# A change to a kernel

A Trainium2 kernel in Tile. Each change is traced through the code before it is run; then its result is given, and at the end why.

## The inputs

From the reference program:

~~~python
D_MODEL = 1024
BATCH = 1
SEQ = 256
DEPTH = 2
EPS = 1e-6
M_HEADS = 4
M_DH = D_MODEL // 8
M_W = M_HEADS * M_DH
M_CHUNK = 128
CONV_K = 4
B_HEADS = 8
B_DH = D_MODEL // 16
B_W = B_HEADS * B_DH
MOBA_BLOCK = 256
MOBA_TOPK = 3
MOBA_QCHUNK = 64
C_HEADS = 8
C_DH = D_MODEL // 16
C_VDH = 2 * C_DH
C_W = C_HEADS * C_VDH
C_QBLOCK = 128
PEER_HEADS = 8
PEER_NKEYS = 128
PEER_N = PEER_NKEYS * PEER_NKEYS
PEER_DK = 256
PEER_TOPK = 16
PEER_TOK_CHUNK = 128
IN_EVEN = 4 * M_W + 2 * M_HEADS + 3 * B_W
MIX_EVEN = M_W + B_W
IN_ODD = 4 * C_HEADS * C_DH + C_HEADS * C_VDH
N_EVEN = (DEPTH + 1) // 2
N_ODD = DEPTH // 2
kernel_name = 'hybrid_mlstm_moba_diffattn_peer_block'
_drawn_inputs = setup_inputs
def setup_inputs(seed: int = 0) -> dict:
    key = jax.random.key(seed)
    ks = jax.random.split(key, 24)
    f32 = jnp.float32
    D = D_MODEL
    def nrm(k, shape, sc):
        return jax.random.normal(k, shape, f32) * sc
    return {
        'x': nrm(ks[0], (BATCH, SEQ, D), 1.0),
        'c': nrm(ks[1], (BATCH, D), 1.0),
        'ada_w': nrm(ks[2], (DEPTH, D, 6 * D), 0.5 * D ** -0.5),
        'ada_b': nrm(ks[3], (DEPTH, 6 * D), 0.01),
        'norm_mix_g': 1.0 + nrm(ks[4], (DEPTH, D), 0.02),
        'norm_ffn_g': 1.0 + nrm(ks[5], (DEPTH, D), 0.02),
        'ev_w_in': nrm(ks[6], (N_EVEN, D, IN_EVEN), D ** -0.5),
        'ev_conv_w': nrm(ks[7], (N_EVEN, CONV_K, 2 * M_W), CONV_K ** -0.5),
        'ev_igate_b': -1.0 + nrm(ks[8], (N_EVEN, M_HEADS), 0.1),
        'ev_fgate_b': jnp.linspace(3.0, 6.0, M_HEADS, dtype=f32) + nrm(ks[9], (N_EVEN, M_HEADS), 0.1),
        'ev_mnorm_g': 1.0 + nrm(ks[10], (N_EVEN, M_HEADS, M_DH), 0.02),
        'ev_qn_g': 1.0 + nrm(ks[11], (N_EVEN, B_DH), 0.02),
        'ev_kn_g': 1.0 + nrm(ks[12], (N_EVEN, B_DH), 0.02),
        'ev_w_out': nrm(ks[13], (N_EVEN, MIX_EVEN, D), MIX_EVEN ** -0.5),
        'od_w_in': nrm(ks[14], (N_ODD, D, IN_ODD), D ** -0.5),
        'od_qn_g': 1.0 + nrm(ks[15], (N_ODD, C_DH), 0.02),
        'od_kn_g': 1.0 + nrm(ks[16], (N_ODD, C_DH), 0.02),
        'od_lam': nrm(ks[17], (N_ODD, 4, C_DH), 0.1),
        'od_onorm_g': 1.0 + nrm(ks[18], (N_ODD, C_VDH), 0.02),
        'od_w_out': nrm(ks[19], (N_ODD, C_W, D), C_W ** -0.5),
        'peer_wq': nrm(ks[20], (DEPTH, D, PEER_HEADS * PEER_DK), D ** -0.5),
        'peer_keys': nrm(ks[21], (DEPTH, 2, PEER_NKEYS, PEER_DK // 2), (PEER_DK // 2) ** -0.5),
        'peer_u': nrm(ks[22], (DEPTH, PEER_N, D), D ** -0.5),
        'peer_v': nrm(ks[23], (DEPTH, PEER_N, D), PEER_HEADS ** -0.5),
    }
def setup_inputs(seed=0):
    import zlib
    import numpy as np
    out = dict(_drawn_inputs(seed))
    spreads = {}
    factors = {'ada_b': 3.621,
     'norm_mix_g': 6.254,
     'norm_ffn_g': 4.589,
     'ev_igate_b': 8.0,
     'ev_mnorm_g': 8.0,
     'ev_qn_g': 8.0,
     'ev_kn_g': 8.0,
     'od_qn_g': 8.0,
     'od_kn_g': 8.0,
     'od_lam': 6.849,
     'od_onorm_g': 8.0}
    for name, (base, spread) in spreads.items():
        noise = np.random.default_rng([zlib.crc32(name.encode()), seed]).standard_normal(out[name].shape)
        drawn = base * np.exp(spread * noise) if base else spread * noise
        out[name] = jnp.asarray(drawn.astype(out[name].dtype))
    for name, factor in factors.items():
        out[name] = (out[name] * factor).astype(out[name].dtype)
    return out
~~~

## The kernel

This version passes the check below. Parts that the changes do not touch are left out, as marked.

~~~python
import math
from contextlib import ExitStack
from itertools import chain
import concourse.bass as bass
import concourse.tile as tile
from concourse import mybir
from concourse.masks import make_identity
F32 = mybir.dt.float32
F32R = mybir.dt.float32r
F16 = mybir.dt.float16
BF16 = mybir.dt.bfloat16
I32 = mybir.dt.int32
# ... lines 13 to 15 left out
AX = mybir.AxisListType
PSUM = bass.MemoryType.PSUM
P = 128
D = 1024
KD = D // P
T = 256
TT = T // P
EPS = 1e-6
NEG = -1e32
NEXP = 128
TOPK = 16
NH = 8
GSC = 32768.0
LAM_INIT = 0.8 - 0.6 * math.exp(-0.3)
DVE_QRY = 1.7
DVE_H = 1.35
# ... lines 32 to 44 stand in the diff
LATE_RING = 15
SIDE1_AT = 7
SIDE_M1 = (4, 3)
# ... lines 48 to 54 stand in the diff
    g_ffn = 112
    conv = 128
    mnorm = 160
    ev_qn = 164
    ev_kn = 165
    od_qn = 166
    od_kn = 167
    onorm = 168
    gate_b = 169
    lam = 170
    c = 174
    width = 182
class Prog:
    def __init__(self, ctx, tc, io, out, taps=None):
        self.ctx, self.tc, self.nc = ctx, tc, tc.nc
        self.io, self.out, self.taps = io, out, taps or {}
# ... lines 71 to 73 left out
    def setup(self):
        nc, tc, ctx = self.nc, self.tc, self.ctx
        self.const = const = ctx.enter_context(tc.tile_pool(name="const", bufs=1, reuse_waits="tile"))
        self.stream = ctx.enter_context(tc.tile_pool(name="stream", bufs=3, reuse_waits="tile"))
        self.raw_ring = self.stream_ring = (self.stream, 3)
        self.feed, self.ready, self.late = [], [], []
        self.tmp = ctx.enter_context(tc.tile_pool(name="tmp", bufs=2, reuse_waits="tile"))
        self.hp = ctx.enter_context(tc.tile_pool(name="hp", bufs=1, reuse_waits="tile"))
        self.ps = ctx.enter_context(tc.tile_pool(name="ps", bufs=2, space=PSUM))
        self.small = const.tile([P, Cols.width], F32, name="small")
        nc.sync.dma_start(self.small, self.io["small"])
        self.xT = const.tile([P, KD, T], F32, name="xT")
        nc.sync.dma_start(self.xT, self.io["xT"])
        self.ident = const.tile([P, P], F32, name="ident")
        make_identity(nc, self.ident)
        self.ones = const.tile([P, 1], F32, name="ones")
# ... lines 90 to 99 stand in the diff
        nc.vector.tensor_copy(self.iota, iota_i)
        self.iota4 = const.tile([P, P, G_TOK], F16, name="iota4")
        nc.vector.tensor_copy(self.iota4, self.iota.unsqueeze(2).to_broadcast([P, P, G_TOK]))
        self.zero = const.tile([P, 1], F16, name="zero")
        nc.vector.memset(self.zero, 0.0)
        self.mod = const.tile([P, 2, 48], F32, name="mod")
        self.gsc = const.tile([P, 2, 2, KD], F32, name="gsc")
        c = self.small[:, Cols.c:Cols.c + 8]
        cact = self.tmp.tile([P, KD], F32, tag="t8b", name="cact")
        e = self.tmp.tile([P, KD], F32, tag="t8", name="c_exp")
        nc.scalar.activation(e, c, AF.Exp, scale=-1.0)
# ... lines 111 to 113 left out
        self.crow = const.tile([P, D], F32, name="crow")
        for half in range(2):
            ps = self.psum("h")
            for k in range(4):
                kd = 4 * half + k
                nc.tensor.matmul(ps[:, k * P:(k + 1) * P], lhsT=cact[:, kd:kd + 1].to_broadcast([P, P]), rhs=self.ident,
                                 start=True, stop=True)
            self.last_crow = nc.vector.tensor_copy(self.crow[:, 512 * half:512 * half + 512], ps)
    def psum(self, tag):
        pool, bufs = (self.ps, 2) if tag in "hg" else (self.ps2, {"l": 2, "t": 2, "acc": 4}[tag])
        return pool.tile([P, 512], F32, tag=tag, name=f"ps_{tag}", bufs=bufs)
# ... lines 125 to 127 left out
        pool, bufs = self.raw_ring
# ... lines 129 to 131 left out
    def split(self, raw, late=None):
        nc = self.nc
        hi = self.stream.tile([P, 1024], F32R, tag="hi", name="hi")
        lo = self.stream.tile([P, 1024], F32R, tag="lo", name="lo")
        def high():
            nc.scalar.copy(hi, raw)
        def low():
            self.last_lo = nc.vector.tensor_tensor(out=lo, in0=raw, in1=hi.bitcast(F32), op=ALU.subtract)
        for part, kd in zip((high, low), late or (None, None)):
            if kd is None:
                part()
            else:
                self.late.append((kd, part))
        return hi, lo
    def wsplit(self, ap):
        return self.split(self.load(ap))
    def mm_col(self, pss, ws, act, kds=range(KD)):
# ... lines 149 to 151 left out
        for step in range(n + SKEW * (len(ws) - 1)):
            for i, (ps, (whi, wlo)) in enumerate(zip(pss, ws)):
# ... lines 154 to 160 left out
    def col_tiles(self, aps, act, tags, kds=range(KD), ws=None, rest=None):
        n = len(tags)
        ws = ws or [self.wsplit(a) for a in aps[:n]]
        pss = [self.psum(t)[:, :T] for t in tags]
        self.mm_col(pss, ws, act, kds)
        yield from enumerate(pss)
        for i, a in enumerate(aps[n:]):
            ps = self.psum(rest(n + i) if rest else "h")[:, :T]
            w = self.take(a)
            self.mm_col([ps], [w], act)
            yield n + i, ps
# ... lines 172 to 177 left out
    def first_tiles(self, aps, late):
        ring, self.raw_ring = self.raw_ring, self.stream_ring
        ws = []
        for a, when in zip(aps, late):
            if when == "stat":
                with self.tc.issue_after(self.last_sq.ins), self.tc.issue_after(self.last_add.ins):
                    ws.append(self.split(self.load(a)))
            elif when and when[0] is None:
                with self.tc.issue_after(self.last_sq.ins):
                    ws.append(self.split(self.load(a), when))
            else:
                ws.append(self.split(self.load(a), when))
        self.raw_ring = ring
        return ws
    def mm_row(self, pss, aps, act):
        nc = self.nc
        ahi, alo = act
        for w4 in range(4):
            whi, wlo = self.take(aps(w4))
            for k2 in range(2):
                kd = 2 * w4 + k2
                s = slice(k2 * 512, k2 * 512 + 512)
                for tt in range(TT):
                    t = slice(tt * P, (tt + 1) * P)
                    nc.tensor.matmul(pss[tt], lhsT=ahi[:, kd, t], rhs=whi[:, s], start=kd == 0, stop=False)
                    nc.tensor.matmul(pss[tt], lhsT=ahi[:, kd, t], rhs=wlo[:, s], start=False, stop=False)
                    nc.tensor.matmul(pss[tt], lhsT=alo[:, kd, t], rhs=whi[:, s], start=False, stop=kd == KD - 1)
            if w4 < 3:
                yield
# ... lines 207 to 219 left out
    def rsqrt(self, out, v):
        self.nc.gpsimd.tensor_tensor(out=out, in0=v, in1=self.mhalf[:, :v.shape[-1]], op=ALU.pow)
    def keep_warm(self, n):
        ps = self.psum("h")
# ... lines 224 to 226 left out
    def norm_stat(self, kd, warm=WARM):
# ... lines 228 to 232 left out
        sq = self.tmp.tile([P, T], F32, tag="nt", name="sq")
        self.last_sq = nc.scalar.activation(sq, self.xT[:, kd, :], AF.Square)
        if kd < KD - 1 or not warm[0]:
            self.last_add = nc.vector.tensor_add(self.sqsum, self.sqsum, sq)
        if kd == KD - 1:
            if warm[0]:
                self.keep_warm(warm[0])
            self.ssq = self.psum("g")
            self.sq_parts = (self.sqsum, sq) if warm[0] else (self.sqsum,)
            for i, part in enumerate(self.sq_parts):
                for tt in range(TT):
                    o = i * TT + tt
                    mm = nc.tensor.matmul(self.ssq[:, o:o + 1], lhsT=part[:, tt * P:(tt + 1) * P], rhs=self.ones,
# ... lines 246 to 249 left out
    def norm_rstd(self):
        nc = self.nc
        v = self.tmp.tile([P, TT], F32, tag="nv", name="nv")
        nc.vector.tensor_scalar(v, self.ssq[:, 0:TT], 1.0 / D, EPS, op0=ALU.mult, op1=ALU.add)
        if len(self.sq_parts) == 2:
            nc.vector.scalar_tensor_tensor(v, self.ssq[:, TT:2 * TT], 1.0 / D, v, op0=ALU.mult, op1=ALU.add)
        r = self.tmp.tile([P, TT], F32, tag="nr", name="nr")
        self.rsqrt(r, v)
        rb = self.psum("g")
        for tt in range(TT):
            nc.tensor.matmul(rb[:, tt * P:(tt + 1) * P], lhsT=r[:, tt:tt + 1].to_broadcast([P, P]), rhs=self.ident,
                             start=True, stop=True)
        return rb[:, :T]
    def norm_apply(self, layer, which, r, t, hhi, hlo, kds=range(KD)):
        nc = self.nc
        sh0 = 0 if which == 0 else 24
        for kd in kds:
            self.last_t = nc.vector.scalar_tensor_tensor(t[:, kd, :], self.xT[:, kd, :], self.gsc[:, layer, which, kd:kd + 1], r,
                                                         op0=ALU.mult, op1=ALU.mult)
            sh = self.mod[:, layer, sh0 + kd:sh0 + kd + 1]
            self.last_h = nc.scalar.activation(hhi[:, kd, :], t[:, kd, :], AF.Identity, bias=sh)
# ... lines 271 to 277 left out
    def norm_lo(self, layer, sh0, t, hhi, hlo, kd):
        self.nc.vector.scalar_tensor_tensor(hlo[:, kd, :], t[:, kd, :], self.mod[:, layer, sh0 + kd:sh0 + kd + 1],
                                            hhi[:, kd, :].bitcast(F32), op0=ALU.add, op1=ALU.subtract)
    def alibi(self, pool):
        nc = self.nc
        di = pool.tile([P, T], I32, tag="sm_p", name="dist_i", bufs=12)
        nc.gpsimd.iota(di, pattern=[[-1, T]], base=P, channel_multiplier=1)
        df = pool.tile([P, T], F32, name="dist_f")
        nc.vector.tensor_copy(df, di)
        nc.gpsimd.affine_select(df, df, pattern=[[-1, T]], base=P, channel_multiplier=1, compare_op=ALU.is_ge, fill=-NEG)
        return df, pool.tile([P, NH, T], F32, name="alibi")
    def alibi_head(self, bias, h):
        with self.tc.issue_after(self.last_z.ins):
# ... lines 291 to 334 stand in the diff
                                       st[:, 0:1])
        nc.vector.tensor_scalar_mul(st[:, 1:2], st[:, 0:1], -1.0)
        nc.scalar.activation(p[:, :n], p[:, :n], AF.Exp, bias=st[:, 1:2], accum_out=st[:, 2:3])
        nc.vector.reciprocal(st[:, 3:4], st[:, 2:3])
        return p, st[:, 3:4], n
    def transpose_p(self, pool, p0, p1):
        nc = self.nc
        ps = self.psum("t")
        nc.tensor.transpose(ps[:, 0:P], p0[:, 0:P], self.ident)
        nc.tensor.transpose(ps[:, P:2 * P], p1[:, 0:P], self.ident)
        nc.tensor.transpose(ps[:, 2 * P:3 * P], p1[:, P:2 * P], self.ident)
        pt = pool.tile([P, 3 * P], F32, tag="pT", name="pT", bufs=3)
        nc.scalar.copy(pt, ps[:, :3 * P])
        return pt
    def residual(self, layer, gate, w_out, act, kds):
        nc = self.nc
        for dt, ps in self.col_tiles([w_out[i] for i in range(KD)], act, ("h", "h", "l"), kds):
            g = self.mod[:, layer, gate + dt:gate + dt + 1]
# ... lines 353 to 360 stand in the diff
        yield
    def mixer0(self):
        nc, tc = self.nc, self.tc
        with ExitStack() as st:
            pool = st.enter_context(tc.tile_pool(name="mix0", bufs=1, reuse_waits="tile"))
            self.psum_phase(st, "psm0")
            h = self.hp.tile([P, 2, KD, T], F32R, tag="x", name="h")
            hhi, hlo = h[:, 0], h[:, 1]
            with tc.issue_after(self.last_crow.ins):
# ... lines 370 to 372 left out
            xn = pool.tile([P, KD, T], F32, tag="yhi", name="xn")
            for half in range(2):
                ks = slice(4 * half, 4 * half + 4)
                nc.vector.tensor_mul(xn[:, ks, :], self.xT[:, ks, :], r.unsqueeze(1).to_broadcast([P, 4, T]))
            ws = []
            for kd in range(KD):
                for _ in chain(self.ada(0, 1, (kd,)), self.ada(0, 0, (kd,))):
                    pass
                if kd in EARLY:
                    ws.append(self.wsplit(self.io["ev_in"][(12, 0, 1)[len(ws)]]))
                g, sh = self.gsc[:, 0, 0, kd:kd + 1], self.mod[:, 0, kd:kd + 1]
                t = self.tmp.tile([P, T], F32, tag="nt", name="ht")
                nc.scalar.activation(hhi[:, kd, :], xn[:, kd, :], AF.Identity, bias=sh, scale=g)
                nc.scalar.activation(t, xn[:, kd, :], AF.Identity, bias=sh, scale=g)
                nc.vector.tensor_tensor(out=hlo[:, kd, :], in0=t, in1=hhi[:, kd, :].bitcast(F32), op=ALU.subtract)
            h = (hhi, hlo)
            yhi = pool.tile([P, KD, T], F32R, tag="yhi", name="yhi")
            ylo = pool.tile([P, KD, T], F32R, name="ylo")
            w_in = self.io["ev_in"]
# ... lines 392 to 414 stand in the diff
                elif i < 9:
                    j = i - 1
                    cw = Cols.conv + 4 * j
                    z = qk[:, j, :]
                    nc.scalar.activation(z, ps, AF.Copy, scale=self.small[:, cw + 3:cw + 4])
# ... lines 420 to 440 stand in the diff
                if i == 8:
                    for j in range(8):
                        sg = pool.tile([P, T], F32, tag="z", name="sg", bufs=8)
                        nc.scalar.activation(sg, qk[:, j, :], AF.Sigmoid)
                        nc.vector.scalar_tensor_tensor(qk[:, j, :], sg, 1.0 if j < 4 else P ** -0.5, qk[:, j, :],
                                                       op0=ALU.mult, op1=ALU.mult)
                for _ in range(ROWS0.get(i, 0)):
                    next(row_steps)
                    nrow += 1
                    self.advance(live)
                    yield
                if i >= 8 and nrow >= 4 and not started:
                    live.append(self.mlstm(pool, rows, qk, mv, mo, yhi, ylo))
                    started = True
            while live:
                self.advance(live)
            yield from self.residual(0, 16, self.io["ev_out"], (yhi, ylo), (4, 5, 6, 0, 1, 2, 3, 7))
    def moba_pair(self, pool, hp, zs, bv, bias, yhi, ylo):
# ... lines 459 to 472 stand in the diff
        pts = []
        for hh in range(2):
            pts.append(self.transpose_p(pool, *pr[hh]))
            yield
        op = self.psum("t")
        for hh in range(2):
            hd = 2 * hp + hh
            sl = slice(64 * hh, 64 * hh + 64)
            pt = pts[hh]
            v = slice(64 * hd, 64 * hd + 64)
            nc.tensor.matmul(op[sl, :T], lhsT=bv[:, 0, v], rhs=pt[:, :T], start=True, stop=False)
            nc.tensor.matmul(op[sl, P:T], lhsT=bv[:, 1, v], rhs=pt[:, T:], start=False, stop=True)
        nc.scalar.copy(yhi[:, 4 + hp, :], op[:, :T])
        nc.vector.tensor_tensor(out=ylo[:, 4 + hp, :], in0=op[:, :T], in1=yhi[:, 4 + hp, :].bitcast(F32),
                                op=ALU.subtract)
        yield
    @staticmethod
    def advance(queue):
        for g in list(queue):
            if next(g, "done") == "done":
                queue.remove(g)
    def mlstm_gates(self, pool, gp, out):
        nc = self.nc
        row = lambda name, n=T: pool.tile([4, n], F32, name=name)
# ... lines 497 to 500 left out
        for _ in range(3):
            yield
        nc.scalar.activation(ab, fr, AF.Abs)
        nc.scalar.activation(ab, ab, AF.Exp, scale=-1.0)
        nc.scalar.activation(ab, ab, AF.Ln, bias=1.0)
        nc.vector.scalar_tensor_tensor(fr, fr, 0.0, ab, op0=ALU.min, op1=ALU.subtract)
        one = row("orow", P)
        nc.vector.memset(one, 1.0)
        for c in range(TT):
            s = slice(c * P, (c + 1) * P)
            nc.vector.tensor_tensor_scan(b[:, s], one, fr[:, s], 0.0, op0=ALU.mult, op1=ALU.add)
# ... lines 512 to 521 left out
        nc.scalar.activation(em, em, AF.Exp, scale=-1.0)
        nc.scalar.activation(w1, M[:, P:], AF.Exp, scale=-1.0, bias=mp[:, 0:1])
        nc.scalar.activation(ke, g[:, :P], AF.Exp, bias=mp[:, 1:2])
        for _ in range(4):
            yield
        ps = self.psum("g")
        for i, r in enumerate((g[:, :P], g[:, P:], em[:, :P], em[:, P:], ke)):
            nc.tensor.transpose(ps[:, 4 * i:4 * i + 4], r, self.ident[:4, :4])
        cols = pool.tile([P, 20], F32, name="mcols")
        nc.vector.tensor_copy(cols, ps[:, :20])
        out["rows"] = negM, w1, cols
    def mlstm(self, pool, rows, qk, mv, mo, yhi, ylo):
        nc = self.nc
        negM, w1, cols = rows["rows"]
        mask = pool.tile([P, P], BF16, name="mmask")
        ident = pool.tile([P, P], BF16, name="ident16")
# ... lines 538 to 545 left out
        for hd in range(4):
            nc.tensor.transpose(kt[:, hd * P:(hd + 1) * P], qk[:, 4 + hd, :P], self.ident)
        kes = pool.tile([P, 4, P], F32, name="kes")
        for hd in range(4):
            nc.vector.tensor_scalar_mul(kes[:, hd, :], kt[:, hd * P:(hd + 1) * P], cols[:, 16 + hd:17 + hd])
        wps = self.psum("t")
        for hd in range(4):
# ... lines 553 to 557 left out
        for two in range(2):
# ... lines 559 to 566 left out
        for c in range(TT):
# ... lines 568 to 574 left out
            for hd in range(4):
                nc.scalar.activation(dt[:, hd, :], dps[:, hd * P:(hd + 1) * P], AF.Exp,
                                     bias=cols[:, 4 * c + hd:4 * c + hd + 1])
            sps = self.psum("t")
            for hd in range(4):
                nc.tensor.matmul(sps[:, hd * P:(hd + 1) * P], lhsT=qk[:, 4 + hd, cs], rhs=qk[:, hd, cs],
# ... lines 581 to 583 left out
            for two in range(2):
                b = pair(self.psum("l"))
                for k in range(2):
                    hd = 2 * two + k
                    nc.tensor.matmul(b[:, k, :], lhsT=dt[:, hd, :], rhs=mv[:, c, hd, :], start=True, stop=c == 0)
# ... lines 589 to 591 left out
            for hd in range(4):
                sq = pool.tile([P, P], F32, tag="msq", name="msq", bufs=2)
                o = 8 + 4 * c + hd
                nc.scalar.activation(sq, num[:, c, hd, :P], AF.Square, accum_out=ds[:, o:o + 1])
# ... lines 596 to 598 left out
        nc.vector.scalar_tensor_tensor(da, ds[:, :8], -1.0, ds[:, :8], op0=ALU.mult, op1=ALU.max)
        nc.vector.tensor_max(da, da, cols[:, 8:16])
        nc.vector.scalar_tensor_tensor(da, da, EPS, da, op0=ALU.mult, op1=ALU.mult)
        nc.vector.scalar_tensor_tensor(da, ds[:, 8:16], 1.0 / P, da, op0=ALU.mult, op1=ALU.add)
        nc.vector.tensor_scalar(da, da, 1e-37, 1e37, op0=ALU.max, op1=ALU.min)
        r = pool.tile([P, 8], F32, name="mr")
        self.rsqrt(r, da)
        yield
        for c in range(TT):
# ... lines 608 to 611 left out
        while not rows.get("mo"):
            yield
        for c in range(TT):
            cs = slice(c * P, (c + 1) * P)
            tps = self.psum("t")
            for hd in range(4):
                nc.tensor.transpose(tps[:, hd * P:(hd + 1) * P], num[:, c, hd, :P], self.ident)
            y = pool.tile([P, 4, P], F32, tag="mD", name="my", bufs=2)
            for hd in range(4):
                nc.vector.scalar_tensor_tensor(y[:, hd, :], tps[:, hd * P:(hd + 1) * P],
                                               self.small[:, Cols.mnorm + hd:Cols.mnorm + hd + 1], mo[:, hd, cs],
                                               op0=ALU.mult, op1=ALU.mult)
            nc.scalar.copy(yhi[:, 0:4, cs], y)
            nc.vector.tensor_tensor(out=ylo[:, 0:4, cs], in0=y, in1=yhi[:, 0:4, cs].bitcast(F32), op=ALU.subtract)
# ... lines 626 to 633 stand in the diff
            self.raw_ring = (pool, 10)
            h = hp.tile([P, 2, KD, T], F32R, tag="x", name="h")
            hhi, hlo = h[:, 0], h[:, 1]
            self.norm_apply(1, 0, self.norm_rstd(), pool.tile([P, KD, T], F32, tag="ylo", name="ht"), hhi, hlo)
            h = (hhi, hlo)
            with tc.issue_after(self.last_h.ins), tc.issue_after(self.last_t.ins):
                self.qk_setup(pool, Cols.od_qn, Cols.od_kn)
                og = pool.tile([P, 1], F32, name="og")
                nc.vector.tensor_scalar_mul(og, self.small[:, Cols.onorm:Cols.onorm + 1], 1.0 - LAM_INIT)
                bias = self.alibi(pool)
            v = pool.tile([P, TT, 1024], F32, name="v")
            yhi = pool.tile([P, KD, T], F32R, name="yhi")
            ylo = pool.tile([P, KD, T], F32R, tag="ylo", name="ylo")
            lam = pool.tile([P, 1], F32, name="lam")
# ... lines 648 to 695 stand in the diff
            yield
        while vhave[0] <= hd:
            yield
        pt = self.transpose_p(pool, *pr)
        yield
        ops = self.psum("t")
        vs = slice(hd * P, (hd + 1) * P)
        nc.tensor.matmul(ops[:, :P], lhsT=pt[:, :P], rhs=v[:, 0, vs], start=True, stop=True)
        nc.tensor.matmul(ops[:, P:T], lhsT=pt[:, P:T], rhs=v[:, 0, vs], start=True, stop=False)
        nc.tensor.matmul(ops[:, P:T], lhsT=pt[:, T:], rhs=v[:, 1, vs], start=False, stop=True)
        on = pool.tile([P, T], F32, tag="on", name="on", bufs=3)
        nc.scalar.copy(on, ops[:, :T])
        ss = pool.tile([P, 2 * TT], F32, tag="oss", name="oss", bufs=3)
        for tt in range(TT):
            sq = pool.tile([P, P], F32, tag="osq", name="osq", bufs=2)
            nc.scalar.activation(sq, on[:, tt * P:(tt + 1) * P], AF.Square, accum_out=ss[:, tt:tt + 1])
        yield
        nc.vector.tensor_scalar(ss[:, :TT], ss[:, :TT], 1.0 / P, EPS, op0=ALU.mult, op1=ALU.add)
        self.rsqrt(ss[:, TT:], ss[:, :TT])
        for tt in range(TT):
            t = slice(tt * P, (tt + 1) * P)
            nc.vector.tensor_scalar_mul(on[:, t], on[:, t], ss[:, TT + tt:TT + tt + 1])
        yield
        tps = self.psum("t")
        for tt in range(TT):
            t = slice(tt * P, (tt + 1) * P)
            nc.tensor.transpose(tps[:, t], on[:, t], self.ident)
        nc.scalar.activation(yhi[:, hd, :], tps[:, :T], AF.Copy, scale=og)
        nc.vector.scalar_tensor_tensor(ylo[:, hd, :], tps[:, :T], og, yhi[:, hd, :].bitcast(F32), op0=ALU.mult,
                                       op1=ALU.subtract)
        yield
    def peer(self, layer, side):
        nc, tc = self.nc, self.tc
        with ExitStack() as st:
            yield from self.peer_body(layer, side, st)
    def peer_body(self, layer, side, st):
        nc, tc = self.nc, self.tc
        ws = self.first_tiles([self.io["wq"][layer, i] for i in range(3)], LATEP)
        self.psum_phase(st, f"psp{layer}")
        tab = st.enter_context(tc.tile_pool(name=f"tab{layer}", bufs=1, reuse_waits="tile"))
        oh = st.enter_context(tc.tile_pool(name=f"oh{layer}", bufs=2, reuse_waits="tile"))
        hp = self.hp
# ... lines 738 to 743 left out
        h2 = hp.tile([P, KD, 2, T], F32R, tag="x", name="h2")
# ... lines 745 to 755 left out
        credit, live = -3.0, True
        for i, ps in self.col_tiles([self.io["wq"][layer, i] for i in range(16)], h, ("acc",) * 3, ws=ws):
# ... lines 758 to 771 left out
        while live:
# ... lines 773 to 778 left out
            with tc.issue_after(self.last_lo.ins):
                while credit > 0 and live:
                    c = next(topk, None)
                    live = c is not None
                    credit -= c or 0
        scr.__exit__(None, None, None)
        a1p = tc.tile_pool(name=f"a1{layer}", bufs=1, reuse_waits="tile")
        A.append(a1p.__enter__().tile([P, 32, T, 2], F32, name="A1"))
# ... lines 787 to 801 left out
        for n, e in enumerate(order):
            if n % 4 == 0:
                if n == 64:
                    a1p.__exit__(None, None, None)
                    late = st.enter_context(tc.tile_pool(name=f"late{layer}", bufs=1, reuse_waits="tile"))
# ... lines 807 to 845 left out
        for two in range(2):
# ... lines 847 to 861 left out
    def h_tile(self, ap, h, A, i, done=0, both=None):
        nc = self.nc
        ps = self.psum("h")
# ... lines 865 to 881 left out
        dst = A[i // 64][:, i % 64 // 2, :, i % 2]
# ... lines 883 to 891 left out
        for tt in range(TT):
# ... lines 893 to 910 left out
    def top_k(self, sp, vals, idxs, tabs):
# ... lines 912 to 915 left out
        for tt in range(TT):
# ... lines 917 to 919 left out
        for tt in range(TT):
            v = vals[:, tt].rearrange("p (h two) k -> p h two k", two=2)
            cand = sp.tile([P, NH, 112], F32, tag="cand", name="cand")
            r1 = cand[:, :, 0:64].rearrange("p h (a b) -> p h a b", a=4)
            nc.vector.tensor_tensor(out=r1, in0=v[:, :, 0, 0:4].unsqueeze(3).to_broadcast([P, NH, 4, 16]),
                                    in1=v[:, :, 1, :].unsqueeze(2).to_broadcast([P, NH, 4, 16]), op=ALU.add)
            r2 = cand[:, :, 64:112].rearrange("p h (a b) -> p h a b", a=12)
# ... lines 927 to 986 left out
    def gate_onehots(self, oh, tabs, t0):
# ... lines 988 to 999 left out
        og = oh.tile([P, 2, P, G_TOK], F16, tag="og", name="og")
# ... lines 1001 to 1005 left out
    def gate_group(self, ohs, A, t0, i_mul):
        nc = self.nc
        ts = slice(t0, t0 + G_TOK)
        oi, og = ohs
# ... lines 1010 to 1013 left out
        pairs = pv.rearrange("p t (i b) -> p i t b", b=2)
        m = i_mul // 2
        for half in range(2):
            lo, hi = 32 * half, 32 * half + 32
            c = min(max(m, lo), hi)
            if lo < c:
                dst = A[half][:, 0:c - lo, ts, :]
                nc.vector.tensor_mul(dst, dst, pairs[:, lo:c])
            if c < hi:
                nc.scalar.copy(A[half][:, c - lo:32, ts, :], pairs[:, c:hi])
    def run(self):
# ... lines 1025 to 1027 left out
        with tc.tile_pool(name="raw0", bufs=8, reuse_waits="tile") as raw0:
            self.raw_ring = (raw0, 8)
            side = chain(*[self.ada(0, cb) for cb in (2, 4, 3)])
            for i, _ in enumerate(self.mixer0()):
                if i >= SIDE_AT:
                    next(side, None)
            for _ in side:
                pass
        self.tap("x_mix0", self.xT)
        for _ in self.peer(0, chain(self.ada(0, 5), *[self.ada(1, cb) for cb in range(6) if cb not in SIDE_M1 + SIDE_P1])):
            pass
        self.tap("x_0", self.xT)
        side = chain(*[self.ada(1, cb) for cb in SIDE_M1])
        for i, _ in enumerate(self.mixer1()):
            if i >= SIDE1_AT:
                next(side, None)
        for _ in side:
            pass
        self.tap("x_mix1", self.xT)
        for _ in self.peer(1, chain(*[self.ada(1, cb) for cb in SIDE_P1])):
            pass
def program(tc, io, out, taps=None):
    with ExitStack() as ctx:
        Prog(ctx, tc, io, out, taps).run()
def layout(x, c, ada_w, ada_b, norm_mix_g, norm_ffn_g, ev_w_in, ev_conv_w, ev_igate_b, ev_fgate_b, ev_mnorm_g,
           ev_qn_g, ev_kn_g, ev_w_out, od_w_in, od_qn_g, od_kn_g, od_lam, od_onorm_g, od_w_out, peer_wq, peer_keys,
           peer_u, peer_v):
    import numpy as np
    def coltiles(w):
        n = w.shape[1] // P
        return np.ascontiguousarray(w.reshape(KD, P, n, P).transpose(2, 1, 0, 3)).reshape(n, P, 1024)
    def rowtiles(w):
        n = w.shape[1] // 512
        return np.ascontiguousarray(w.reshape(4, 2, P, n, 512).transpose(3, 0, 2, 1, 4)).reshape(n, 4, P, 1024)
    def cols(v):
        return np.asarray(v).reshape(-1, P).T
    pad = lambda v: np.concatenate([v, np.zeros((P - v.shape[0],) + v.shape[1:], v.dtype)])
    small = np.concatenate([
        cols(ada_b), cols(norm_mix_g), cols(norm_ffn_g),
        np.asarray(ev_conv_w)[0].reshape(4, 8, P).transpose(2, 1, 0).reshape(P, 32),
        cols(ev_mnorm_g),
        *[np.concatenate([np.asarray(g)[0], np.asarray(g)[0]])[:, None] for g in (ev_qn_g, ev_kn_g, od_qn_g, od_kn_g)],
        cols(od_onorm_g),
        pad(np.concatenate([ev_igate_b[0], np.zeros(28, np.float32), ev_fgate_b[0]]))[:, None],
        pad(np.asarray(od_lam)[0].T),
        cols(c)], axis=1)
# ... lines 1074 to 1089 stand in the diff
        "keysT": np.ascontiguousarray(np.asarray(peer_keys).transpose(0, 3, 1, 2)),
        "uT": np.ascontiguousarray(np.asarray(peer_u).reshape(2, NEXP, P, KD, P).transpose(0, 1, 4, 3, 2)).reshape(
            2, NEXP, P, 1024),
        "v": np.asarray(peer_v).reshape(2, NEXP, P, 1024),
    }
def kernel(**inputs):
    import numpy as np
    import concourse.bacc as bacc
    from concourse.bass_utils import run_bass_kernel_spmd
    nc = bacc.Bacc("TRN2", target_bir_lowering=False, num_devices=1)
    arrays, io = {}, {}
    for name, a in layout(**{k: np.asarray(v) for k, v in inputs.items()}).items():
        arrays[f"in_{name}_dram"] = a
        io[name] = nc.dram_tensor(f"in_{name}_dram", a.shape, mybir.dt.from_np(a.dtype), kind="ExternalInput").ap()
    out = nc.dram_tensor("out_0_dram", (P, KD, T), F32, kind="ExternalOutput").ap()
    with tile.TileContext(nc) as tc:
        program(tc, io, out)
    r = run_bass_kernel_spmd(nc, [arrays], core_ids=[0])
    got = r.results[0]["out_0_dram"]
    return np.ascontiguousarray(got.transpose(2, 1, 0)).reshape(1, T, D)
~~~

## The check

Each version is built for the chip and then run in the instruction-level simulator with its race detector on. The run must end, and the outputs must be finite and agree with the reference within bounds. A version can fail by a data race, a semaphore race, a deadlock, NaN or inf, wrong values, a read of memory that it has not written, or a refusal by the build. The simulator fills memory that was never written with NaN and refuses most reads of bytes that still belong to an earlier tile. Tile gives a tile its slot at its first write; tiles of one tag take their slots in the order in which the code first writes them, while other ready work may be reordered; a deadlock over slots is found when the kernel is built.

## Change 1, to the kernel above

~~~diff
--- before.py
+++ after.py
@@ -32,13 +32,13 @@
 I_STOP = 120
 G_TOK = 4
 J_ACT = 5
-V0_AT = 5
 SIDE_P2 = 52
 SKEW = 2
+QK_ROWS = 2
 MERGE_OF = (4, 3)
 LATE1 = ("stat", (None, 2), (None, 4))
 LATEP = (None, None, (None, 3))
-ROWS0 = {4: 1, 5: 1, 6: 1, 7: 1, 8: 4}
+ROWS0 = {4: 1, 5: 1, 6: 1, 7: 1, 8: 12}
 AHEAD = 2
 WARM = (3, 5)
 SIDE_AT = 14
@@ -48,7 +48,6 @@
 SIDE_P1 = (5,)
 SIDE_N = ((8, 24), (0, 8))
 EARLY = (4, 5, 7)
-V1_AT = 15
 class Cols:
     ada_b = 0
     g_mix = 96
@@ -90,10 +89,6 @@
         nc.vector.memset(self.ones, 1.0)
         self.mhalf = const.tile([P, 8], F32, name="mhalf")
         nc.vector.memset(self.mhalf, -0.5)
-        self.ind2 = const.tile([P, 2], F32, name="ind2")
-        nc.vector.memset(self.ind2, 0.0)
-        nc.vector.memset(self.ind2[0:64, 0:1], 1.0)
-        nc.vector.memset(self.ind2[64:128, 1:2], 1.0)
         self.iota = const.tile([P, P], F16, name="iota")
         iota_i = self.tmp.tile([P, P], I32, tag="nt", name="iota_i")
         nc.gpsimd.iota(iota_i, pattern=[[1, P]], base=0, channel_multiplier=0)
@@ -291,44 +286,57 @@
             self.nc.scalar.activation(bias[1][:, h, :], bias[0], AF.Copy, scale=-(2.0 ** (-(h + 1))))
     def qk_setup(self, pool, gq, gk):
         nc = self.nc
-        self.qsel = pool.tile([4, 4, 64], F32R, name="qsel")
-        nc.vector.tensor_copy(self.qsel, self.ident[:4, :4].unsqueeze(2).to_broadcast([4, 4, 64]))
         self.qcols = pool.tile([P, 2], F32, name="qcols")
         nc.vector.tensor_scalar_mul(self.qcols[:, 0:1], self.small[:, gq:gq + 1], 0.125)
         nc.vector.tensor_copy(self.qcols[:, 1:2], self.small[:, gk:gk + 1])
-    def qk_norm(self, pool, zs):
-        nc = self.nc
-        ss = self.psum("g")
-        for i, z in enumerate(zs):
-            s = pool.tile([P, T], F32, tag="qsq", name="qsq", bufs=2)
-            nc.scalar.activation(s, z, AF.Square)
-            for tt in range(TT):
-                o = tt * 4 + 2 * i
-                nc.tensor.matmul(ss[:, o:o + 2], lhsT=s[:, tt * P:(tt + 1) * P], rhs=self.ind2, start=True, stop=True)
-        v = pool.tile([P, 8], F32, tag="qv", name="qv", bufs=2)
-        nc.vector.tensor_scalar(v, ss[:, 0:8], 1.0 / 64, EPS, op0=ALU.mult, op1=ALU.add)
-        r = pool.tile([P, 8], F32, tag="qr", name="qr", bufs=2)
-        self.rsqrt(r, v)
+    def qk_rows(self, pool, aps, h, tag, begin):
+        pss = [self.psum(tag) for _ in range(TT)]
+        yield from self.mm_row(pss, aps, h)
+        begin(pss)
+        yield
+    def qk_norm(self, pool, pss, heads):
+        nc = self.nc
+        split = lambda x: x.rearrange("p (a b) -> p a b", b=64)
+        rs = []
+        for ps in pss:
+            sq = pool.tile([P, 512], F32, tag="qsq", name="qsq", bufs=2)
+            nc.scalar.activation(sq, ps, AF.Square)
+            v = pool.tile([P, 8], F32, tag="qv", name="qv", bufs=4)
+            nc.vector.tensor_reduce(v, split(sq), AX.X, ALU.add)
+            nc.vector.tensor_scalar(v, v, 1.0 / 64, EPS, op0=ALU.mult, op1=ALU.add)
+            r = pool.tile([P, 8], F32, tag="qr", name="qr", bufs=4)
+            self.rsqrt(r, v)
+            rs.append(r)
         for _ in range(2):
             yield
-        rt = ss[:, T:]
-        for tt in range(TT):
-            nc.tensor.transpose(rt[:4, tt * P:(tt + 1) * P], r[:, tt * 4:tt * 4 + 4], self.ident)
-        rows = pool.tile([4, 2, T], F32R, tag="qrows", name="qrows", bufs=2)
-        nc.scalar.copy(rows[:, 0, :], rt[:4, :T])
-        nc.vector.tensor_tensor(out=rows[:, 1, :], in0=rt[:4, :T], in1=rows[:, 0, :].bitcast(F32), op=ALU.subtract)
-        yield
-        b = self.psum("g")
-        for i, z in enumerate(zs):
-            bi = b[:, i * T:(i + 1) * T]
-            sel = self.qsel[:, 2 * i:2 * i + 2, :].rearrange("p a b -> p (a b)")
-            for part in range(2):
-                nc.tensor.matmul(bi, lhsT=sel, rhs=rows[:, part, :], start=part == 0, stop=part == 1)
-            nc.vector.scalar_tensor_tensor(z, z, self.qcols[:, i:i + 1], bi, op0=ALU.mult, op1=ALU.mult)
-    def softmax(self, pool, lg, q, k, h, qt, bias):
-        nc = self.nc
+        zn = []
+        for ps, r in zip(pss, rs):
+            z = pool.tile([P, 512], F32, tag="zn", name="zn", bufs=QK_ROWS)
+            nc.vector.tensor_tensor(out=split(z), in0=split(ps), in1=r.unsqueeze(2).to_broadcast([P, 8, 64]), op=ALU.mult)
+            zn.append(z)
+        yield
+        for i, begin in enumerate(heads):
+            tps = self.psum("t")
+            for qk in range(2):
+                for tt in range(TT):
+                    o = qk * T + tt * P
+                    nc.tensor.transpose(tps[:, o:o + P], zn[tt][:, qk * T + i * P:qk * T + i * P + P], self.ident)
+            zs = []
+            for qk in range(2):
+                z = pool.tile([P, T], F32, tag="z", name="z", bufs=8)
+                self.last_z = nc.scalar.activation(z, tps[:, qk * T:qk * T + T], AF.Copy, scale=self.qcols[:, qk:qk + 1])
+                zs.append(z)
+            begin(zs)
+            yield
+    def logits(self, lg, zs, qt):
         n = P * (qt + 1)
-        nc.tensor.matmul(lg[:, :n], lhsT=q[:, qt * P:(qt + 1) * P], rhs=k[:, :n], start=True, stop=True)
+        for hh in range(2):
+            sl = slice(64 * hh, 64 * hh + 64)
+            self.nc.tensor.matmul(lg[:, hh * T:hh * T + n], lhsT=zs[0][sl, qt * P:(qt + 1) * P], rhs=zs[1][sl, :n],
+                                  start=True, stop=True)
+    def softmax(self, pool, lg, h, qt, bias):
+        nc = self.nc
+        n = P * (qt + 1)
         p = pool.tile([P, T], F32, tag="sm_p", name="sm_p", bufs=12)
         st = pool.tile([P, 4], F32, tag="sm_s", name="sm_s", bufs=24)
         nc.vector.tensor_tensor_reduce(p[:, :n], lg[:, :n], bias[1][:, h, T - n:], 1.0, NEG * 2, ALU.add, ALU.max,
@@ -353,8 +361,8 @@
             nc.vector.scalar_tensor_tensor(self.xT[:, dt, :], ps, g, self.xT[:, dt, :], op0=ALU.mult, op1=ALU.add)
             self.norm_stat(dt)
             yield
-    def project_rows(self, aps, h, dst):
-        pss = [self.psum("h") for _ in range(TT)]
+    def project_rows(self, aps, h, dst, tag="h"):
+        pss = [self.psum(tag) for _ in range(TT)]
         yield from self.mm_row(pss, aps, h)
         for tt in range(TT):
             self.nc.scalar.copy(dst[:, tt], pss[tt].rearrange("p (a b) -> p a b", a=dst.shape[2]))
@@ -392,23 +400,29 @@
             live = []
             qk = pool.tile([P, 8, T], F32, name="qk")
             mo = pool.tile([P, 4, T], F32, name="mo")
-            cols = [12] + list(range(8)) + [13, 17, 14, 18, 15, 19, 16, 20, 8, 9, 10, 11]
+            cols = [12] + list(range(12))
             mv = pool.tile([P, TT, 4, P + 1], F32, name="mv")
             nc.vector.memset(mv[:, :, :, P:], 1.0)
             bv = pool.tile([P, TT, 1, 512], F32, name="bv")
             rows = {}
-            zs = []
             cols = [w_in[c] for c in cols]
             row_aps = [self.io["ev_v"][n, w4] for n in range(2) for w4 in range(4)]
+            row_aps += [self.io["ev_qk"][n, w4] for n in range(2) for w4 in range(4)]
             self.feed, n = [], 0
-            for i in range(3, 21):
+            for i in range(3, 13):
                 self.feed.append(cols[i])
                 self.feed += row_aps[n:n + ROWS0.get(i, 0)]
                 n += ROWS0.get(i, 0)
-            row_steps = chain(*[self.project_rows(lambda w4, n=n: self.io["ev_v"][n, w4], h, dst)
-                                for n, dst in ((0, mv[:, :, :, :P]), (1, bv))])
+            row_steps = [self.project_rows(lambda w4, n=n: self.io["ev_v"][n, w4], h, dst)
+                         for n, dst in ((0, mv[:, :, :, :P]), (1, bv))]
+            def pairs(n):
+                heads = [lambda zs, hp=2 * n + k: live.append(self.moba_pair(pool, hp, zs, bv[:, :, 0], bias, yhi, ylo))
+                         for k in range(2)]
+                return self.qk_rows(pool, lambda w4: self.io["ev_qk"][n, w4], h, "gh"[n],
+                                    lambda pss: live.append(self.qk_norm(pool, pss, heads)))
+            row_steps = chain(*row_steps, pairs(0), pairs(1))
             nrow, started = 0, False
-            tag0 = lambda i: "t" if min(ROWS0) < i <= max(ROWS0) else "h"
+            tag0 = lambda i: "t" if min(ROWS0) < i <= max(ROWS0) else "h" if i < 9 or i > 10 else "g"
             for i, ps in self.col_tiles(cols, h, ("h", "h", "l"), ws=ws, rest=tag0):
                 if i == 0:
                     live.append(self.mlstm_gates(pool, ps, rows))
@@ -420,21 +434,13 @@
                     for s in range(1, 4):
                         nc.vector.scalar_tensor_tensor(z[:, s:], ps[:, :T - s], self.small[:, cw + 3 - s:cw + 4 - s],
                                                        z[:, s:], op0=ALU.mult, op1=ALU.add)
-                elif i < 17:
-                    z = pool.tile([P, T], F32, tag="z", name="z", bufs=8)
-                    self.last_z = nc.scalar.copy(z, ps)
-                    zs.append(z)
-                    if len(zs) == 2:
-                        live.append(self.moba_pair(pool, (i - 10) // 2, zs, bv[:, :, 0], bias, yhi, ylo))
-                        zs = []
                 else:
-                    j = i - 17
-                    nc.scalar.copy(mo[:, j, :], ps)
+                    nc.scalar.copy(mo[:, i - 9, :], ps)
                 if i == 6:
                     bias = self.alibi(pool)
                     self.qk_setup(pool, Cols.ev_qn, Cols.ev_kn)
                 self.advance(live)
-                if i == 20:
+                if i == 12:
                     nc.scalar.activation(mo, mo, AF.Sigmoid)
                     rows["mo"] = True
                 yield
@@ -459,14 +465,13 @@
         nc = self.nc
         for hh in range(2):
             self.alibi_head(bias, 2 * hp + hh)
-        yield from self.qk_norm(pool, zs)
         yield
         pr = [[], []]
         for qt in range(TT):
             lg = self.psum("l")
+            self.logits(lg, zs, qt)
             for hh in range(2):
-                sl = slice(64 * hh, 64 * hh + 64)
-                p, rc, n = self.softmax(pool, lg[:, hh * T:], zs[0][sl, :], zs[1][sl, :], 2 * hp + hh, qt, bias)
+                p, rc, n = self.softmax(pool, lg[:, hh * T:], 2 * hp + hh, qt, bias)
                 nc.vector.tensor_scalar_mul(p[:, :n], p[:, :n], rc)
                 pr[hh].append(p)
             yield
@@ -626,8 +631,9 @@
             yield
     def mixer1(self):
         nc, tc, hp = self.nc, self.tc, self.hp
-        w_in = self.io["od_in"]
-        ws = self.first_tiles([w_in[0], w_in[8], w_in[1]], LATE1)
+        od_qk, od_v = [[[self.io[name][n, w4] for w4 in range(4)] for n in range(self.io[name].shape[0])]
+                       for name in ("od_qk", "od_v")]
+        ws = self.first_tiles(od_qk[0][:3], LATE1)
         with ExitStack() as st:
             pool = st.enter_context(tc.tile_pool(name="mix1", bufs=1, reuse_waits="tile"))
             self.psum_phase(st, "psm1")
@@ -648,48 +654,40 @@
             live, zs, vhave = [], [], [0]
             def values(n):
                 dst = v[:, :, 512 * n:512 * n + 512].unsqueeze(2)
-                for _ in self.project_rows(lambda w4: self.io["od_v"][n, w4], h, dst):
-                    self.advance(live)
-                    yield
+                yield from self.project_rows(lambda w4: od_v[n][w4], h, dst, "hg"[n])
                 vhave[0] = 4 * n + 4
-            cols = [w_in[8 * k + hd] for hd in range(NH) for k in range(2)]
-            od_v = [[self.io["od_v"][n, w4] for w4 in range(4)] for n in range(2)]
-            self.feed = cols[3:V0_AT + 1] + od_v[0] + cols[V0_AT + 1:V1_AT + 1] + od_v[1] + cols[V1_AT + 1:]
-            for i, ps in self.col_tiles(cols, h, ("h", "h", "l"), ws=ws):
-                z = pool.tile([P, T], F32, tag="z", name="z", bufs=8)
-                self.last_z = nc.scalar.copy(z, ps)
-                zs.append(z)
-                if len(zs) == 2:
-                    live.append(self.diff_head(pool, i // 2, zs, v, vhave, bias, lam, og, yhi, ylo))
-                    zs = []
-                if i == 3:
+            def heads(n, tag):
+                begin = [lambda zs, hd=2 * n + k: live.append(self.diff_head(pool, hd, zs, v, vhave, bias, lam, og, yhi, ylo))
+                         for k in range(2)]
+                return self.qk_rows(pool, lambda w4: od_qk[n][w4], h, tag,
+                                    lambda pss: live.append(self.qk_norm(pool, pss, begin)))
+            self.ready = ws
+            self.feed = od_qk[0][3:] + od_qk[1] + od_v[0] + od_qk[2] + od_qk[3] + od_v[1]
+            for i, _ in enumerate(chain(heads(0, "h"), heads(1, "g"), values(0), heads(2, "g"), heads(3, "h"), values(1))):
+                if i == 5:
                     lp = self.small[0:64, Cols.lam:Cols.lam + 4].rearrange("p (a b) -> p a b", b=2)
                     pr = pool.tile([64, 2], F32, name="lam_pr")
                     nc.vector.tensor_mul(pr, lp[:, :, 0], lp[:, :, 1])
-                    lps = self.psum("g")
+                    lps = self.psum("t")
                     nc.tensor.matmul(lps[:, 0:2], lhsT=self.ones[0:64, :].to_broadcast([64, P]), rhs=pr, start=True, stop=True)
                     le = pool.tile([P, 2], F32, name="lam_e")
                     nc.scalar.activation(le, lps[:, 0:2], AF.Exp)
                     nc.vector.scalar_tensor_tensor(lam, le[:, 0:1], LAM_INIT, le[:, 1:2], op0=ALU.add, op1=ALU.subtract)
                 self.advance(live)
                 yield
-                if i == V0_AT:
-                    yield from values(0)
-                if i == V1_AT:
-                    yield from values(1)
             while live:
                 self.advance(live)
             yield from self.residual(1, 16, self.io["od_out"], (yhi, ylo), range(KD))
     def diff_head(self, pool, hd, zs, v, vhave, bias, lam, og, yhi, ylo):
         nc = self.nc
         self.alibi_head(bias, hd)
-        yield from self.qk_norm(pool, zs)
         yield
         pr = []
         for qt in range(TT):
             lg = self.psum("l")
-            p1, r1, n = self.softmax(pool, lg, zs[0][0:64, :], zs[1][0:64, :], hd, qt, bias)
-            p2, r2, _ = self.softmax(pool, lg[:, T:], zs[0][64:128, :], zs[1][64:128, :], hd, qt, bias)
+            self.logits(lg, zs, qt)
+            p1, r1, n = self.softmax(pool, lg, hd, qt, bias)
+            p2, r2, _ = self.softmax(pool, lg[:, T:], hd, qt, bias)
             nc.vector.tensor_scalar(p2[:, :n], p2[:, :n], r2, lam, op0=ALU.mult, op1=ALU.mult)
             nc.vector.scalar_tensor_tensor(p1[:, :n], p1[:, :n], r1, p2[:, :n], op0=ALU.mult, op1=ALU.subtract)
             pr.append(p1)
@@ -1074,16 +1072,19 @@
     w = np.asarray(ev_w_in)[0]
     z = lambda n: np.zeros((D, n), w.dtype)
     gates = np.concatenate([w[:, 2048:2052], z(28), w[:, 2052:2056], z(92)], axis=1)
-    ev = np.concatenate([w[:, 0:1024], w[:, 1536:2048], gates, w[:, 2056:3080]], axis=1)
+    ev = np.concatenate([w[:, 0:1024], w[:, 1536:2048], gates], axis=1)
+    def pairs(q, k):
+        return rowtiles(np.concatenate([m[:, i:i + T] for i in range(0, q.shape[1], T) for m in (q, k)], axis=1))
     o = np.asarray(od_w_in)[0]
     return {
         "xT": np.ascontiguousarray(np.asarray(x)[0].reshape(T, KD, P).transpose(2, 1, 0)),
         "small": np.ascontiguousarray(small),
         "ada_w": np.ascontiguousarray(np.asarray(ada_w).transpose(0, 2, 1)).reshape(2, 6, KD, P, D),
         "ev_in": coltiles(ev),
+        "ev_qk": pairs(w[:, 2056:2568], w[:, 2568:3080]),
         "ev_v": rowtiles(np.concatenate([w[:, 1024:1536], w[:, 3080:3592]], axis=1)),
         "ev_out": coltiles(np.asarray(ev_w_out)[0]),
-        "od_in": coltiles(o[:, 0:2048]),
+        "od_qk": pairs(o[:, 0:1024], o[:, 1024:2048]),
         "od_v": rowtiles(o[:, 2048:3072]),
         "od_out": coltiles(np.asarray(od_w_out)[0]),
         "wq": np.stack([coltiles(np.asarray(peer_wq)[i]) for i in range(2)]),
~~~

### Trace

1. Hunks in order.
- Constants: `V0_AT`, `V1_AT` go; `QK_ROWS = 2`; `ROWS0[8]` goes from 4 to 12.
- `setup`: `ind2` removed.
- `qk_setup` loses `qsel`. New `qk_rows`. `qk_norm` now reads two row-major PSUM tiles (tags `qsq` [128,512], `qv`, `qr`, `zn`, `z`, PSUM `t`). New `logits`; `softmax` loses its matmul.
- `project_rows` takes a PSUM tag.
- `mixer0`: 13 column tiles, row steps 8 to 16, `pairs(n)` on tags `g`, `h`; new `tag0`; `mo[:, i - 9]`; sigmoid at `i == 12`.
- `moba_pair` and `diff_head` call `logits` and then `softmax`.
- `mixer1`: six row projections on h, g, h, g, h, g; `lam` at `i == 5` on tag `t`.
- `layout`: `ev_qk`, `od_qk`; `od_in` removed.

2. Layout. `pairs` concatenates q[0:256], k[0:256], q[256:512], k[256:512], so block n holds 256 q and 256 k columns. `zn[tt][:, qk*T + i*P : +128]` picks q or k columns 256n+128i, which is pair `hp = 2n+i`. The old code used column tile `8*k + hd`, 128 columns at 128·hd of q and of k: the same columns. `split` with b=64 gives 8 groups of 64, one per sub-head, as `ind2` summed before. After the transpose the partition is the feature, so `qcols[:, qk]` (gain repeated twice over 128 partitions) scales correctly. `ev` now has 13 tiles, with gates at 12 and o-gates at 8 to 11; `cols[9..12]` are `w_in[8..11]`, written to `mo[:, 0..3]`. The values agree.

3. Feed counts. `ROWS0` sums to 4+12 = 16, `row_aps` has 16 entries, and each projection yields 3 times in `mm_row` plus once, 4×4 = 16 steps. In `mixer1`, `ready` holds `od_qk[0][:3]` and the feed continues in chain order: 1+4·5 = 21 tiles, plus 3, equals 24 takes. `take` is left out. The counts match.

4. Operands. `tensor_tensor(out=split(z), in0=split(ps), in1=r...)` has one PSUM input; the Trainium skill (PSUM — Partial Sum Buffer) allows VectorE one. `rsqrt` on GpSimd uses SBUF `v`, `r` of width 8, matching `mhalf` [128,8]. `tensor_reduce` reads SBUF `sq`. All are legal.

5. First writers. `last_z` in `mixer0` is now first set in `qk_norm` before `begin(zs)`, so `alibi_head` finds it. `qcols` is written at `i == 6`, first read during the `i == 8` row steps. In `mixer1`, `qk_norm(0)` is appended at step 3 and advanced at once: squares at 3, yield at 4, `zn` at 5, head 0 begun at 6. `diff_head(0)` does `alibi_head` at 7 and reads `lam` at 8; `lam` is written at 5. Each read has its writer earlier.

6. PSUM slots in `mixer1`, two per tag. `heads(0)` holds h for steps 0–3, released by `zn` at 5; `values(0)` takes h at 8. `heads(1)` holds g for 4–7, `zn` at 9; `heads(2)` takes g at 12, `zn` at 17; `values(1)` takes g at 20. `heads(3)` takes h at 16, after the copies of step 11. Tiles of tag `t` are read in the step that writes them. `zn` (bufs 2) of group 0 is last read at 7 and rewritten at 9. Tag `z` (8): hd0 and hd1 are read by step 10; the ninth tile comes at 18. Tag `sm_p` (12): heads 0, 1 take 8 tiles at steps 8–11; `vhave` becomes 4 at step 12, so they transpose at 12; head 2 allocates at 12. Heads 4, 5 allocate 8 at steps 20–22, head 6 allocates 4 more in the drain, and `vhave` reaches 8 after step 23. The `p2` tiles die early. No cycle over slots appears.

7. PSUM slots in `mixer0`. Row steps 5–8 (`bv`, h), 9–12 (`pairs(0)`, g), 13–16 (`pairs(1)`, h) run inside `i == 8`. The gate transposes on g came around `i = 7`. `qk_norm(0)` starts at step 12, `zn` at 14, heads at 15 and 16. `qk_norm(1)` squares at 16, yields at `i = 9`, writes `zn` at `i = 10`. `tag0` gives g for i = 9, 10 (free since step 14) and h for 11, 12 (free since `i = 10`). The schedule is consistent. Column 8's `ps` on `t` is read before the row steps. The eight `sg` tiles on tag `z` are all consumed before the first `z`.

8. Space. `qsq` grows by 2 KiB per partition, `zn` adds 4 KiB, `qrows` (4 KiB) and `qsel` (1 KiB) go. Net growth is about 1 KiB; the total cannot be formed.

9. `logits`. For `hh = 0`, `lhsT=zs[0][0:64, ...]` starts at partition 0; for `hh = 1`, `zs[0][64:128, ...]` starts at partition 64. These are row tiles 0 and 64 with K = 64. Both write `lg`, one `psum("l")` tile of [128,512] fp32, one 2 KiB bank, on all 128 partitions: columns 0:128 and 256:384 for qt = 0, columns 0:256 and 256:512 for qt = 1. Does anything keep the two writes apart? The Trainium skill (PSUM — Partial Sum Buffer) states that different row tiles may not access one bank at the same time, that software has to synchronise them, and that such writes into one bank × quadrant were measured to raise the collision error. Matmuls start and end in program order, but the Trainium skill (TensorE: Matmul & The Clock Gate) shows matmuls on distinct row groups running concurrently, a few ns apart.

10. The wait that was removed. In the old `softmax`, the first matmul was followed by the VectorE `tensor_tensor_reduce(p, lg[:, :n], ...)`, and the second matmul into `lg[:, T:]` came after that read in the code. Tile serialises same-bank accesses of two engines within a tensor, so the chain ran matmul 0, VectorE read, matmul 1. Now `self.logits(lg, zs, qt)` emits both matmuls back to back before any `softmax`. Between two TensorE instructions Tile gives queue order only, which does not cover row tiles. The columns are disjoint and both inputs come from the same `z` tiles, so no data dependency separates them. Nothing orders the two writes into the bank.

11. The `start=True` flags. The second matmul clears the bank's written-bits, but neither group accumulates afterwards, so the data of the first stays readable. This adds no value fault.

12. Weighing. Layout, feeds, first writers and slot lifetimes close in steps 2–7. The open fault is step 10: two unordered row-tile writes into one PSUM bank, first met in `moba_pair` for hp = 0, qt = 0 of `mixer0`, and repeated in every `diff_head`. It is present on every schedule. A space refusal remains a small possibility. The forecast is a PSUM bank conflict, reported as a data race.

Verdict before the run: it fails with a data race (chance of passing: 22 in 100).

### Result

The version failed with a data race.

~~~text
PsumBankConflict: PSUM bank conflict (core 0): PE WRITE(ps_l_1068) and the earlier PE WRITE(ps_l_1068) both use PSUM bank 5, partitions 0-31, and nothing orders them: the earlier instruction is PE instruction #458 and engine PE is only synchronized with PE instructions through #417. PSUM collision: two Tensor Engine matmuls from different row tiles (stationary operands at SBUF partitions 0 and 64, tiling mode 64x128) write the same PSUM bank quadrant (partitions 0-127 and 0-127) without ordering. The PE array runs different row tiles of one tiling mode concurrently; on trn2 this is NRT error 1004 (PSUM_COLLISION) at 4 or more fp32 columns per matmul and silently wrong sums at 1-2 columns.
Prior Instruction I-1069 :  PE Matmult wait:S[Activation_49]>=82 out=[dt.float32@ps_l_1068_set:[[512, 128], [1, 128]]] in=[dt.float32@z_983_set:[[256, 64], [1, 128]], dt.float32@z_981_set:[[256, 64], [1, 128]]] start_tensor_calc=True stop_tensor_calc=True tile_size=(64, 128) tile_position=(0, 0) 
Current Instruction I-1070 :  PE Matmult out=[dt.float32@ps_l_1068_set+256:[[512, 128], [1, 128]]] in=[dt.float32@z_983_set+16384:[[256, 64], [1, 128]], dt.float32@z_981_set+16384:[[256, 64], [1, 128]]] start_tensor_calc=True stop_tensor_calc=True tile_size=(64, 128) tile_position=(64, 0)  update:S[PE_49]+=2
~~~

## Trying a fix

Step 10 found it. I-1069 and I-1070 are the two matmuls of one `logits` call, at tile positions (0, 0) and (64, 0), both writing `ps_l_1068` in bank 5. A repair must put the VectorE read back between them in both callers, `moba_pair` and `diff_head`.

~~~diff
--- before.py
+++ after.py
@@ -329,10 +329,9 @@
             begin(zs)
             yield
-    def logits(self, lg, zs, qt):
+    def logits(self, lg, zs, qt, hh):
         n = P * (qt + 1)
-        for hh in range(2):
-            sl = slice(64 * hh, 64 * hh + 64)
-            self.nc.tensor.matmul(lg[:, hh * T:hh * T + n], lhsT=zs[0][sl, qt * P:(qt + 1) * P], rhs=zs[1][sl, :n],
-                                  start=True, stop=True)
+        sl = slice(64 * hh, 64 * hh + 64)
+        self.nc.tensor.matmul(lg[:, hh * T:hh * T + n], lhsT=zs[0][sl, qt * P:(qt + 1) * P], rhs=zs[1][sl, :n],
+                              start=True, stop=True)
     def softmax(self, pool, lg, h, qt, bias):
         nc = self.nc
@@ -470,6 +469,6 @@
         for qt in range(TT):
             lg = self.psum("l")
-            self.logits(lg, zs, qt)
             for hh in range(2):
+                self.logits(lg, zs, qt, hh)
                 p, rc, n = self.softmax(pool, lg[:, hh * T:], 2 * hp + hh, qt, bias)
                 nc.vector.tensor_scalar_mul(p[:, :n], p[:, :n], rc)
@@ -686,6 +685,7 @@
         for qt in range(TT):
             lg = self.psum("l")
-            self.logits(lg, zs, qt)
+            self.logits(lg, zs, qt, 0)
             p1, r1, n = self.softmax(pool, lg, hd, qt, bias)
+            self.logits(lg, zs, qt, 1)
             p2, r2, _ = self.softmax(pool, lg[:, T:], hd, qt, bias)
             nc.vector.tensor_scalar(p2[:, :n], p2[:, :n], r2, lam, op0=ALU.mult, op1=ALU.mult)
~~~

The second matmul now follows `tensor_tensor_reduce` on the same `lg` tile, so Tile makes it wait for that read, which itself waited for the first matmul. The version before the change passed with this order. No tile is added, and the failing version already built, so space and slots should hold. The remaining risk is a later fault in code the run had not reached, such as `mixer1` values; it looks small. Chance of passing: 88 in 100.

The patched version passed the check.

The run confirms the cure: the two writes of `lg` are again ordered through the VectorE read, in both callers; the patched version was not run on a chip. "A repair must put the VectorE read back" is false: a PSUM tile for each row tile would also do. The patch gives up the back-to-back pair of matmuls, so these can no longer overlap. The row-major projections stay.

## Why change 1 failed

The rule comes from the Trainium skill (PSUM — Partial Sum Buffer): different row tiles may not write one bank at the same time, disjoint columns or not, and software must order them. Before the change, the VectorE read in `softmax` stood between the two writes, and Tile orders same-bank accesses of two engines.

A chip would be harmed: the same page reports the collision error at 4 or more fp32 columns, and these matmuls have at least 128.

The trace in hindsight. Steps 9 and 10 decided it, and they hold.

One count in step 6 is false: "heads 0, 1 take 8 tiles at steps 8–11". Head 1 is begun at step 7, does `alibi_head` at 8 and allocates its `sm_p` tiles at 9 and 10, so the range is 8–10. Head 2 is begun at 10, does `alibi_head` at 11 and allocates at 12, as the trace says.

Step 3 rested on the left-out `take`, and step 7 on unprinted lines of `mlstm_gates`, which may yield; step 8 formed no total. By the printed yields alone, the gate transposes of step 7 come in the row step of `i = 5`, because the row steps of `i = 4` and `i = 5` advance `live` too; "around `i = 7`" holds only if the unprinted lines yield as well. The failing version's build completed, which settles the space doubt and the slot-cycle checks. The pass of the patched version bears out the layout, the feeds and the first writers. The message does not name the caller; `moba_pair` in `mixer0` is likely.

To carry over. When a change leaves two matmuls from different row tiles (here K = 64 at partitions 0 and 64) with nothing but the TensorE queue between them, check whether they write the same quadrant of one PSUM bank, and whether a read by another engine used to order them.
